# A change to a kernel

A Trainium2 kernel in Tile. Each change is traced through the code before it is run; then its result is given, and at the end why.

## The inputs

From the reference program:

~~~python
D_MODEL = 1024
BATCH = 1
SEQ = 256
DEPTH = 2
GRID_W = 64
CTX_LEN = 256
CHUNK = 128
GM_HEADS = 4
GM_HD = 64
GM_W = GM_HEADS * GM_HD
ATT_HEADS = 8
KV_HEADS = 2
HEAD_DIM = 64
Q_PER_KV = ATT_HEADS // KV_HEADS
ATT_W = ATT_HEADS * HEAD_DIM
KV_W = KV_HEADS * HEAD_DIM
WINDOW = 128
ROPE_BASE = 10000.0
SSM_HEADS = 4
SSM_HD = 64
SSM_W = SSM_HEADS * SSM_HD
SSM_GROUPS = 2
SSM_STATE = 128
BC_W = SSM_GROUPS * SSM_STATE
CONV_K = 5
XBC_W = SSM_W + 2 * BC_W
MIX_W = GM_W + ATT_W + SSM_W
IN_SIZES = (GM_W, GM_W, ATT_W, KV_W, KV_W, SSM_W, XBC_W, 2 * SSM_HEADS)
IN_W = 2 * GM_W + ATT_W + 2 * KV_W + SSM_W + XBC_W + 2 * SSM_HEADS
D_FF = 2816
N_EXPERTS = 8
TOP_K = 2
N_DENSE = (DEPTH + 1) // 2
N_MOE = DEPTH // 2
EPS = 1e-6
kernel_name = "hybrid_parallel_mixer_dit_trunk"
~~~

The reference program's inputs, by name, type and shape:

~~~text
x: float32 [1, 256, 1024]
c: float32 [1, 1024]
ctx: float32 [1, 256, 1024]
c_ctx: float32 [1024]
w_mod: float32 [2, 1024, 6144]
b_mod: float32 [2, 6144]
norm1_g: float32 [2, 1024]
norm2_g: float32 [2, 1024]
w_in: float32 [2, 1024, 2312]
w_out: float32 [2, 1024, 1024]
gm_v_g: float32 [2, 256]
gm_ws: float32 [2, 4, 128, 128]
gm_bs: float32 [2, 4, 128]
att_q_g: float32 [2, 64]
att_k_g: float32 [2, 64]
att_sink: float32 [2, 8]
ssm_conv_w: float32 [2, 5, 768]
ssm_conv_b: float32 [2, 768]
ssm_dt_bias: float32 [2, 2, 4]
ssm_a_log: float32 [2, 2, 4]
ssm_d: float32 [2, 4]
ssm_norm_g: float32 [2, 256]
ffn_w_gate: float32 [1, 1024, 2816]
ffn_w_up: float32 [1, 1024, 2816]
ffn_w_down: float32 [1, 2816, 1024]
moe_router: float32 [1, 1024, 8]
moe_w_gate: float32 [1, 8, 1024, 2816]
moe_w_up: float32 [1, 8, 1024, 2816]
moe_w_down: float32 [1, 8, 2816, 1024]
~~~

## The kernel

This version passes the check below. Parts that the changes do not touch are left out, as marked.

~~~python
import contextlib
from contextlib import ExitStack
import numpy as np
import concourse.bass as bass
import concourse.tile as tile
from concourse import mybir
F32 = mybir.dt.float32
F32R = mybir.dt.float32r
I32 = mybir.dt.int32
U32 = mybir.dt.uint32
AF = mybir.ActivationFunctionType
ALU = mybir.AluOpType
AX = mybir.AxisListType.X
PSUM = bass.MemoryType.PSUM
P = 128
D = 1024
KB = D // P
# ... lines 18 to 24 left out
NCH = NFB // 2
EPS = 1e-6
NEG = -1e30
CONV_K = 5
# ... lines 29 to 37 left out
PARAMS = {}
NPARAM = 0
for _n, _w in (("b_mod", 2 * 48), ("g1", 2 * KB), ("g2", 2 * KB), ("conv_w", 2 * 6 * CONV_K), ("conv_b", 2 * 6),
               ("qg", 2), ("kg", 2), ("ssm_d", 2 * 2), ("ssm_g", 2 * 2), ("dt_bias", 2 * 8), ("a_log", 2 * 8),
               ("sink", 2 * 8)):
    PARAMS[_n] = (NPARAM, _w)
    NPARAM += _w
# ... lines 45 to 72 left out
    row, col = (t // 64).astype(f32), (t % 64).astype(f32)
# ... lines 74 to 83 left out
def pack(inp):
# ... lines 85 to 98 left out
    par = np.zeros((P, NPARAM), f32)
# ... lines 100 to 111 left out
    for n, src in (("dt_bias", "ssm_dt_bias"), ("a_log", "ssm_a_log"), ("sink", "att_sink")):
        put(n, np.broadcast_to(a[src].reshape(1, 16), (P, 16)))
    o["params"] = par
# ... lines 115 to 134 left out
    gu = mo[:, :, 0:2].reshape(NE, NCH, 2, P, 4, 2, 256)
    for j, n in enumerate(("moe_w_gate", "moe_w_up")):
        gu[:, :, :, :, :, j] = a[n][0].reshape(NE, 2, 4, P, NCH, 256).transpose(0, 4, 1, 3, 2, 5)
    mo[:, :, 2] = a["moe_w_down"][0].reshape(NE, NCH, 2, P, D).transpose(0, 1, 3, 2, 4).reshape(NE, NCH, P, 2048)
    assert np.shares_memory(gu, mo)
    o["moe"] = mo
    return o
class Order:
# ... lines 143 to 160 left out
    def wait(self, cond):
        self.poll()
        for _ in range(200000):
# ... lines 164 to 169 left out
    def fg(self, gen):
        for _ in gen:
# ... lines 172 to 177 left out
class Weights:
    def __init__(self, net, items, nraw, nhi):
# ... lines 180 to 184 left out
        self.raw, self.hl, self.at = {}, {}, {}
        self.land, self.ready = {}, {}
        self.queue = self.splits = 0.0
    def _load(self):
        i = self.i_load
        _, src, width, _ = self.items[i]
        net = self.net
        if isinstance(src, tuple):
            _, p, c, j = src
            src = net.d["moe"][0, c, j] if p == NE - 1 else net.d["moe"][bass.ds(net.expert(p), 1), c, j].rearrange("e p f -> p (e f)")
        pool, bufs = self.ring[self.at_ring]
        self.at_ring = (self.at_ring + 1) % len(self.ring)
        t = pool.tile([P, WW if pool is net.wp else 2048], F32, tag="raw", name="wraw", bufs=bufs)
        net.nc.sync.dma_start(t[:, :width], src)
        self.raw[i] = t
        self.at[i] = net.o.clk
# ... lines 201 to 207 left out
    def _split(self, halves=2):
        i = self.i_split
        _, _, width, split = self.items[i]
# ... lines 211 to 216 left out
        if not self.half:
            n = self.nsplit % self.nhi
            self.nsplit += 1
            pool, bufs = (net.wp, 2) if n < 2 else (net.mp, self.nhi - 2)
# ... lines 221 to 227 left out
        for h in range(self.half, min(n, self.half + halves)):
            cs = slice(width // n * h, width // n * (h + 1))
            nc.scalar.activation(hi[:, cs], t[:, cs], AF.Copy)
            nc.vector.tensor_tensor(lo[:, cs], t[:, cs], hi[:, cs].bitcast(F32), op=ALU.subtract)
# ... lines 232 to 241 left out
    def _due(self, i, need):
# ... lines 243 to 245 left out
        if not net.routed:
            return net.o.clk - self.at[i] > net.LAG
        return net.o.clk > self.land[i] and net.o.clk > self.splits - net.SPLIT / 2
    def advance(self, need=-1):
        while True:
            moved = False
            while self.i_load < len(self.items) and self.i_load - min(self.raw, default=self.i_load) < self.nraw and \
                    (self.net.routed or self.items[self.i_load][0][0] not in ("gu", "dn") or self.items[self.i_load][0][1] == NE - 1):
# ... lines 254 to 274 left out
    def done(self, n=1):
        for _ in range(n):
# ... lines 277 to 285 left out
class Net:
# ... lines 287 to 291 left out
    def dump(self, name, ap, src=slice(None)):
        if name in self.dbg:
            self.nc.sync.dma_start(self.dbg[name][:, src] if src != slice(None) else self.dbg[name], ap)
    def G(self, shape=None, dt=F32, name="g"):
        return self.gp.tile(shape or [P, 512], dt, tag="g", name=name)
    def bulk(self, name):
        return self.pp.tile([P, 512], F32, tag="b", name=name, bufs=self.nb)
    def bank(self, name="ps"):
        return self.pp.tile([P, 512], F32, tag="c", name=name, bufs=self.nc_banks)
# ... lines 301 to 304 left out
    def mm(self, out, l, r, start, stop):
        n = 1
        for x in r.shape[1:]:
            n *= x
        f = 1 if (l.dtype == F32R and n >= 256) else 4
        self.o.clk += f * max(n, 64) * 0.000422 + 0.002
        self.nc.tensor.matmul(out, l, r, start=start, stop=stop)
    def tp(self, out, src, n=P):
        self.o.clk += 0.11
        ident = self.c("ident")
        self.nc.tensor.transpose(out, src, ident if n == P else ident[0:n, 0:n])
# ... lines 316 to 319 left out
    def par(self, name, a=0, b=None):
        o, w = PARAMS[name]
        return self.params[:, o + a:o + (w if b is None else b)]
    def col(self, name, i):
        o, _ = PARAMS[name]
        return self.params[:, o + i:o + i + 1]
    def rsqrt(self, ps, scale, n):
        nc = self.nc
        v, l, e = self.G(name="rs_v"), self.G(name="rs_l"), self.G(name="rs_e")
        nc.scalar.activation(v[:, :n], ps, AF.Identity, bias=self.eps, scale=scale)
        self.act_fn(l[:, :n], v[:, :n], AF.Ln)
        self.act_fn(e[:, :n], l[:, :n], AF.Exp, scale=-0.5)
# ... lines 332 to 335 left out
    def rsqrt_narrow(self, s, scale, n):
        nc = self.nc
        v, t, e = self.small([P, n], "nv"), self.small([P, n], "nl"), self.small([P, n], "ne")
        nc.vector.tensor_scalar(v, s, scale, EPS, op0=ALU.mult, op1=ALU.add)
        self.act_fn(t, v, AF.Ln)
        self.act_fn(e, t, AF.Exp, scale=-0.5)
# ... lines 342 to 360 left out
    def split(self, hi, lo, src):
        self.nc.scalar.activation(hi, src, AF.Copy)
        self.nc.vector.tensor_tensor(lo, src, hi.bitcast(F32), op=ALU.subtract)
    def mods(self, l, ns):
        ps = self.bulk("modp")
        for i, n in enumerate(ns):
# ... lines 367 to 378 left out
        rows = self.G(name="modrows")
        self.nc.scalar.activation(rows, ps, AF.Copy)
        self.o.spawn(self.mods_end(l, ns, rows), 1)
        yield
    def mods_end(self, l, ns, rows):
        nc = self.nc
        yield 0.8
        pt = self.bank("modt")
        for j in range(4):
            self.tp(pt[:, P * j:P * j + P], rows[:, P * j:P * j + P])
        m = self.modT[l]
        src = pt.rearrange("p (b g m) -> p b m g", b=4, g=4)
        for i, n in enumerate(ns):
            nc.vector.tensor_reduce(m[:, 4 * n:4 * n + 4, :], src[:, :, 2 * i:2 * i + 2, :], axis=AX, op=ALU.add)
# ... lines 393 to 396 left out
    def norm(self, l, which, xready, halves=False):
        nc = self.nc
        ps = self.pp.tile([P, 512], F32, tag="n", name="ssq", bufs=1)
# ... lines 400 to 406 left out
        last = KB - 2 if halves else KB
        for k in range(last):
# ... lines 409 to 420 left out
        sc = None
# ... lines 422 to 426 left out
        def apply(ks, s, r):
            cs = slice(256 * s, 256 * s + 256)
            for k in ks:
                u = self.G(name="nu")
                nc.vector.scalar_tensor_tensor(u[:, cs], self.xT[k][:, cs], sc[:, k, s:s + 1], r, op0=ALU.mult, op1=ALU.mult)
                sh = m[:, a + k, s:s + 1]
                hi, lo = his[k][:, cs], los[k][:, cs]
                nc.scalar.activation(hi, u[:, cs], AF.Identity, bias=sh)
                if k % 2:
                    nc.scalar.activation(u[:, cs], u[:, cs], AF.Identity, bias=sh)
                    nc.gpsimd.tensor_tensor(lo, u[:, cs], hi.bitcast(F32), op=ALU.subtract)
                else:
                    nc.vector.scalar_tensor_tensor(lo, u[:, cs], sh, hi.bitcast(F32), op0=ALU.add, op1=ALU.subtract)
        if halves:
            for s in (1, 0):
# ... lines 442 to 444 left out
                if s == 1:
# ... lines 446 to 449 left out
                    if mods_in():
                        sc = self.scales(l, which)
            if sc is None:
                yield from until(mods_in)
                sc = self.scales(l, which)
# ... lines 455 to 466 left out
        sc = self.scales(l, which)
# ... lines 468 to 472 left out
    def scales(self, l, which):
        sc = self.small([P, KB, 2], "sc")
        gain = self.par("g1" if which == 0 else "g2", KB * l, KB * l + KB)
        self.nc.vector.scalar_tensor_tensor(sc, self.modT[l][:, 24 * which + 8:24 * which + 16, :], 1.0,
                                            gain.unsqueeze(2).to_broadcast([P, KB, 2]), op0=ALU.add, op1=ALU.mult)
        return sc
# ... lines 479 to 503 left out
    def mixer_fg(self, l):
# ... lines 505 to 508 left out
        self.gvg = self.ka.tile([P, 256], F32, tag="gvg", name="gvg")
        self.gws = self.ka.tile([P, 4, P], F32, tag="gws", name="gws")
        self.gbs = self.ka.tile([P, 2, P], F32, tag="gbs", name="gbs")
        if l == 0:
            nc.sync.dma_start(self.const[:, 2 * P:], self.d["consts"][:, 2 * P:NKEEP])
            self.consta = self.ka.tile([P, NCONST - NKEEP], F32, name="consta")
# ... lines 515 to 530 left out
        for i, it in enumerate(order):
# ... lines 532 to 539 left out
    def fg_kv(self, l, act, y0):
# ... lines 541 to 543 left out
        self.nc.scalar.activation(vraw, vps, AF.Copy)
# ... lines 545 to 555 left out
    def fg_g(self, l, act, y0):
# ... lines 557 to 559 left out
        for tp in range(2):
            g = self.G(name="gv") if tp >= y0 // CTX else None
            for i in range(2):
# ... lines 563 to 566 left out
                if g is not None:
                    nc.scalar.activation(g[:, 256 * i:256 * i + 256], ps[:, :256], AF.Copy)
# ... lines 569 to 579 left out
        if all(t is not None for t in self.xbc):
# ... lines 581 to 583 left out
    def fg_u(self, l, act, y0):
        yield from self.pair(l, 0, ("gup", "gup"), act, (y0, y0))
        self.gus = self.evac("gu", y0)
        self.o.spawn(self.gmlp_s(), 2)
    def evac(self, name, y0):
        ts = []
        for j in range(2):
            t = self.G(name=name)
            self.nc.scalar.activation(t[:, y0:], self.ps[j][:, :T - y0], AF.Copy)
# ... lines 593 to 610 left out
    def outproj(self, l):
# ... lines 612 to 615 left out
        def split():
            for i in order:
# ... lines 618 to 621 left out
                self.dump(f"mix{l}_{i}", self.mix[i][:, y0:], slice(y0, T))
# ... lines 623 to 627 left out
    def outproj_fg(self, l, his, los, order, lat_only):
        o, y0 = self.o, self.y0
        o.wait(lambda: len(his) == 8)
        if lat_only:
            self.kax.close()
            self.mk = self.pools.enter_context(self.tc.tile_pool(name="mk", bufs=1, side="right", reuse_waits="tile"))
# ... lines 634 to 636 left out
        for ch in range(4):
            w = self.w.get(("wout", l, ch))
            ps = [self.bulk("op") for _ in range(2)]
# ... lines 640 to 652 left out
    def conv(self, blk, ps, c0):
# ... lines 654 to 658 left out
        nc.scalar.activation(xp[:, s0:, 2:258], ps[:, :T - c0].rearrange("p (s t) -> p s t", t=256), AF.Copy)
        acc = self.G(name="convacc")
        av = acc.rearrange("p (s t) -> p s t", t=256)[:, s0:, :]
        o = (l * 6 + blk) * CONV_K
        mid = CONV_K // 2
        nc.scalar.activation(acc[:, c0:], ps[:, :T - c0], AF.Identity, bias=self.col("conv_b", l * 6 + blk), scale=self.col("conv_w", o + mid))
        for t in (0, 1, 3, 4):
            nc.vector.scalar_tensor_tensor(av, xp[:, s0:, t:t + 256], self.col("conv_w", o + t), av, op0=ALU.mult, op1=ALU.add)
        self.xbc[blk] = acc
    def head_norm(self, ps, n, gcol):
# ... lines 669 to 674 left out
        pm = self.bank("hms")
# ... lines 676 to 680 left out
    def rope(self, dst):
        nc = self.nc
        pr = self.bank("rot")
# ... lines 684 to 698 left out
    def make_k(self, ps):
# ... lines 700 to 707 left out
        pw = self.bank("ksw")
        self.mm(pw, self.c("swap"), t, True, True)
        kd = [self.G(name=f"kd{i}") for i in range(2)]
        for kv in range(2):
            a, b = slice(64 * kv, 64 * kv + 64), slice(64 - 64 * kv, P - 64 * kv)
            nc.vector.tensor_copy(kd[kv][a, :], t[a, :])
            nc.scalar.activation(kd[kv][b, :], pw[b, :], AF.Copy)
        yield 2.0
        self.k = kd
    def make_v(self, vraw):
        yield 1.0
        pv = self.bank("vt")
# ... lines 720 to 722 left out
        self.nc.scalar.activation(vtok, pv, AF.Copy)
        yield 1.0
        self.v = vtok
    def attention(self, b):
# ... lines 727 to 731 left out
        hs = slice(8 * l + 2 * b, 8 * l + 2 * b + 2)
        def scores(s, qb):
# ... lines 734 to 737 left out
            for h in range(2):
                ps = self.pp.tile([P, 512], F32, tag="n", name="S", bufs=1) if h == self.SN else self.bank("S")
# ... lines 740 to 750 left out
            for h in range(2):
                p = self.G(name="prob")
                self.act_fn(p[:, :nk], S[h][:, :nk], AF.Exp, bias=nm[:, h:h + 1], scale=0.125, accum_out=sm[:, h:h + 1])
# ... lines 754 to 761 left out
        def turned(s, qb, pr, PT):
            nk = 256 if s == 0 else 512
            for h in range(2):
                pt = self.bank("PTp")
                for j in range(nk // P):
                    self.tp(pt[:, P * j:P * j + P], pr[h][:, P * j:P * j + P])
                for j in range(nk // 256):
                    src = pt[:, 256 * j:256 * j + 256].rearrange("p (j q) -> p j q", q=P)
                    nc.scalar.activation(PT[h][j][:, :, qb, :], src, AF.Copy)
        def values(s, PT):
            po = self.bank("pv")
# ... lines 773 to 777 left out
            nc.scalar.activation(out[:, 256 * s:256 * s + 256], po[:, :256], AF.Copy)
        units = [(s, qb) for s in range(y0 // CTX, 2) for qb in range(2)]
        pend, PT = [], None
        for i in range(len(units) + self.AD[l]):
# ... lines 782 to 784 left out
            if i >= self.AD[l]:
                (s, qb), pr = pend.pop(0)
                if qb == 0:
                    PT = [[self.G([P, 2, 2, P], name="PT") for _ in range(s + 1)] for h in range(2)]
# ... lines 789 to 794 left out
    def gmlp_v(self, act, w, t, ps):
        whi, wlo = w
        his, los = act
        ts = slice(P * t, P * t + P)
        for k in range(KB):
            ws = slice(GD * k, GD * k + GD)
# ... lines 801 to 816 left out
    def gmlp_s(self):
# ... lines 818 to 829 left out
        for b in range(2):
            gu = gus[b]
            ps = self.bank("gs")
# ... lines 833 to 840 left out
            nc.gpsimd.tensor_tensor(o[:, y0:], o[:, y0:], gu[:, y0:], op=ALU.mult)
            self.mix[b] = o
            yield 1.0
    def ssd_dt(self, dtp):
# ... lines 845 to 849 left out
        self.act_fn(z, z, AF.Exp, scale=-1.0)
# ... lines 851 to 866 left out
        ps = self.bank("acp")
# ... lines 868 to 882 left out
    def ssd(self):
# ... lines 884 to 889 left out
        for lst, src in ((xt, 0), (bt, 2)):
            for pair in range(2):
                pt = self.bank("tok")
                for t in range(2):
                    for j in range(2):
                        tb = 2 * pair + t
                        self.tp(pt[:, 256 * t + P * j:256 * t + P * j + P], xbc[src + j][:, P * tb:P * tb + P])
                g = self.G(name="tokm")
                (nc.vector.tensor_copy(g, pt) if src else nc.scalar.activation(g, pt, AF.Copy))
# ... lines 899 to 901 left out
        def scaled(src, coef, tb, d, name):
            o = self.ka.tile([P, 256], F32, tag=name, name=name, bufs=3)
            nc.gpsimd.tensor_tensor(o.rearrange("p (h e) -> p h e", e=64), tok(src, tb).rearrange("p (h e) -> p h e", e=64),
# ... lines 905 to 908 left out
        for i in range(4):
# ... lines 910 to 916 left out
            for d in range(2):
                tb = tbs[d]
                ps = self.bank("st")
                for g in range(2):
                    self.mm(ps[:, P * g:P * g + P], tok(bt, tb)[:, P * g:P * g + P], xw[d][:, P * g:P * g + P], True, True)
                S = self.ka.tile([P, 256], F32, tag="S", name="S", bufs=7)
# ... lines 923 to 929 left out
        ysb = [self.G(name="ysb") for _ in range(2)]
        for tb in range(y0 // P, TB):
            ts = slice(P * tb, P * tb + P)
            yield 0.1
            pg = self.bank("Gp")
# ... lines 935 to 937 left out
            for d in range(2):
                tri = self.c("tri_b" if d else "tri_f")
                pa = self.bank("acB")
                for h in range(4):
                    self.mm(pa[:, P * h:P * h + P], da[:, tb, 4 * d + h:4 * d + h + 1].to_broadcast([P, P]), tri, True, True)
                gm = self.ka.tile([P, 2, P], F32, tag="gmask", name="gmask", bufs=2)
# ... lines 944 to 963 left out
            py = self.bank("y")
            for b in range(2):
                for i, (a, m) in enumerate(terms):
                    for h in (2 * b, 2 * b + 1):
                        self.mm(py[64 * (h % 2):64 * (h % 2) + 64, P * b:P * b + P], a[:, 64 * h:64 * h + 64], m[:, P * h:P * h + P],
                                i == 0, i == len(terms) - 1)
            for b in range(2):
                nc.vector.scalar_tensor_tensor(ysb[b][:, ts], xbc[b][:, ts], self.col("ssm_d", 2 * l + b), py[:, P * b:P * b + P],
# ... lines 972 to 974 left out
    def ssd_gate(self):
# ... lines 976 to 986 left out
        ps = self.bank("gss")
# ... lines 988 to 995 left out
    def ffn_up(self, fs, act, mids, cuts=((0, T),)):
# ... lines 997 to 1000 left out
        for a, b in cuts:
            last = b == cuts[-1][1]
            groups = [[i] for i in range(len(fs))] if last else [list(range(len(fs)))]
            for grp in groups:
                yield from self.project([(ps[i][j][:, a:b], ws[i], lambda t, k, j=j: t[:, D * j + P * k:D * j + P * k + P], a, b - a)
                                         for i in grp for j in range(2)], act)
                if last:
# ... lines 1008 to 1016 left out
    def ffn_down(self, l, g, mids, nf):
        his, los = [m[0] for m in mids[:nf]], [m[1] for m in mids[:nf]]
        del mids[:nf]
        for ch in range(4):
            w = self.w.get(("fdn", g, ch))
            ps = [self.bulk("fd") for _ in range(2)]
# ... lines 1023 to 1047 left out
    def plan(self):
# ... lines 1049 to 1080 left out
        for g, fs in enumerate((range(9), range(9, 17), range(17, 22))):
# ... lines 1082 to 1092 left out
        for kind, p, c in self.steps():
            for i in (range(2) if kind == "gu" else (2,)):
                key = (kind, p, c, i) if kind == "gu" else (kind, p, c)
                it.append((key, ("moe", p, c, i), 2048, self.wide(p) + (p == 0)))
        return it
    def phase_a(self):
        o = self.o
        o.fg(self.mods(0, [0, 1, 2, 3]))
        for l in range(2):
# ... lines 1102 to 1104 left out
            if self.stop == f"mix{l}":
                o.drain()
                for i in range(8):
                    self.dump(f"xm{l}_{i}", self.xT[i])
# ... lines 1109 to 1116 left out
            for g, (fs, nf) in enumerate(((range(9), 8), (range(9, 17), 8), (range(17, 22), 6))):
# ... lines 1118 to 1136 left out
    def latent_norm(self, l, xready):
        nc = self.nc
        ps = self.pp.tile([P, 512], F32, tag="n", name="ssq", bufs=1)
        yield from until(lambda: all((l, j) in self.mods_done for j in range(6, 10)))
        sc, shift = self.scales(l, 1), self.modT[l][:, 24:32, :]
        self.hs = [(sc[:, k, 1:2], shift[:, k, 1:2]) for k in range(KB)]
        rt = [self.bank("rt") for _ in range(2)]
# ... lines 1144 to 1147 left out
        nc.vector.tensor_tensor(self.wr, self.wr, sc[:, :, 1:2].to_broadcast([P, KB, NE]), op=ALU.mult)
# ... lines 1149 to 1166 left out
        for t in range(2):
            nc.scalar.activation(self.hr[t], self.acc[:, t, :], AF.Copy, scale=rc[:, t:t + 1])
        self.logits = L
    def route(self):
# ... lines 1171 to 1191 left out
        for i, o in enumerate((o1, o2)):
# ... lines 1193 to 1198 left out
        pc = self.bank("pos")
        both = self.mask.rearrange("p t e -> p (t e)")
# ... lines 1201 to 1224 left out
        def places(src, name):
            d = self.once([P, 2, NE + 1], name, F32)
            h = self.once([P, 2, NE, NE], "plh")
            for t in range(2):
                nc.vector.tensor_tensor(h[:, t], src[:, t, :].unsqueeze(1).to_broadcast(sq), eq, op=ALU.mult)
# ... lines 1230 to 1233 left out
        self.gate = places(self.gatee, "gate")
        nc.vector.tensor_copy(self.gate[:, :, NE:NE + 1], self.gate[:, :, 0:1])
# ... lines 1236 to 1250 left out
    def prelude(self, l):
        nc = self.nc
        self.accset = False
        self.mod5row = self.mk.tile([P, D], F32, name="mod5row")
        self.acc = self.mk.tile([P, 2, D], F32, name="acc")
        for q in range(2):
            yield from until(lambda: (l, 10 + q) in self.mods_done)
            pt = self.bank("m5")
            for j in range(4):
                self.mm(pt[:, P * j:P * j + P], self.modT[l][:, 40 + 4 * q + j, 1:2].to_broadcast([P, P]), self.c("ident"), True, True)
            nc.scalar.activation(self.mod5row[:, 512 * q:512 * q + 512], pt, AF.Copy)
        for q in range(2):
            yield from until(lambda: all((4 * q + j, 1) in self.xready for j in range(4)))
            yield 1.5
            for t in range(2):
                pt = self.bank("xT")
                for j in range(4):
                    self.tp(pt[:, P * j:P * j + P], self.xT[4 * q + j][:, CTX + P * t:CTX + P * t + P])
                nc.scalar.activation(self.acc[:, t, 512 * q:512 * q + 512], pt, AF.Copy)
        self.accset = True
    def expert(self, p):
        if p not in self.ex_reg:
            self.ex_reg[p] = self.nc.values_load(self.regs[:, p:p + 1], engines=[mybir.EngineType.SP], min_val=0, max_val=NE - 1)
        return self.ex_reg[p]
    def gather(self, g):
        nc = self.nc
        places = self.GROUPS[g]
        m = len(places)
        wide = self.wide(places[0])
        assert len({self.slots(p) for p in places}) == 1
        ns = self.slots(places[0])
        oh = [self.mp.tile([P, 192], F32, tag="oh", name="oh", bufs=2) for _ in range(2)]
        for i, p in enumerate(places):
            for t in range(2):
                nc.vector.tensor_scalar(oh[t][:, ns * i:ns * i + ns], self.c("iota", 0, ns),
                                        self.pos0[:, t, 0:1] if p == NE - 1 else self.pos[:, t, p:p + 1], None, op0=ALU.is_equal)
        yield 1.5
        if wide:
            x = self.mp.tile([P, 2, KB, P], F32R, tag="xw", name="xw", bufs=2)
        else:
            x = self.mp.tile([P, m, KB, self.slots(places[0])], F32, name=f"xs{g}", bufs=1)
        n = m * self.slots(places[0])
        nk = min(KB, 512 // n if n != 192 else 2)
        for k in range(0, KB, nk):
            ps = self.bank("xe")
            for j in range(nk):
                for t in range(2):
                    self.mm(ps[:, n * j:n * j + n], self.hr[t][:, P * (k + j):P * (k + j) + P], oh[t][:, :n], t == 0, t == 1)
            src = ps[:, :n * nk].rearrange("p (j i s) -> p i j s", j=nk, i=m)
            h = self.mp.tile([P, nk, P], F32, tag="xsum", name="h", bufs=self.YB) if wide else None
            for j in range(nk):
                sc, sh = self.hs[k + j]
                nc.scalar.activation(h[:, j, :] if wide else x[:, :, k + j, :], src[:, 0, j, :] if wide else src[:, :, j, :], AF.Identity,
                                     scale=sc, bias=sh)
            if wide:
                self.split(x[:, 0, k:k + nk, :], x[:, 1, k:k + nk, :], h)
            yield 1.0
        for i, p in enumerate(places):
            self.xe[p] = (x[:, 0], x[:, 1]) if wide else x[:, i]
    def onehot(self, p):
        nc = self.nc
        yield from until(lambda: len(self.ohT) < 3)
        self.ohT[p] = None
        oh = self.mp.tile([P, 2, P], F32, tag="oh1", name="oh1", bufs=1)
        n = self.slots(p)
        for t in range(2):
            nc.vector.tensor_scalar(oh[:, t, :].rearrange("p (a b) -> p a b", b=n), self.c("iota", 0, n).unsqueeze(1).to_broadcast([P, P // n, n]),
                                    self.pos0[:, t, 0:1] if p == NE - 1 else self.pos[:, t, p:p + 1], None, op0=ALU.is_equal)
        yield 1.5
        pt = self.bank("ohT")
        for t in range(2):
            self.tp(pt[:, P * t:P * t + P], oh[:, t, :])
        ohT = self.mp.tile([P, 2, P], F32R, tag="ohT", name="ohT", bufs=3)
        nc.scalar.activation(ohT.rearrange("p a b -> p (a b)"), pt[:, :256], AF.Copy)
        yield 1.0
        self.ohT[p] = ohT
    SU = 4.0
    YB = 1
    NRAW, MKRAW = 4, 5
    MPRAW, HL_B, LAG, NS = 3, 2, 6.0, 2
    PIECE, LANDS, SPLIT = 2.45, 4.8, 1.15
# ... lines 1332 to 1338 stand in the diff
        out = []
        for p, counts in self.RUNS:
            n = NCH if p is not None else max(counts)
            for i in range(n):
                ns = [q.pop(0) for q, m in zip(small, counts) for _ in range(m * (i + 1) // n - m * i // n)]
                out.append(((p, i) if p is not None else None, ns))
        assert not any(small)
        return out
    def steps(self):
        pw, pn, out = None, [], []
        for w, ns in self.rounds() + [(None, [])]:
            out += [("gu", *w)] if w else []
            out += [("dn", *pw)] if pw else []
            for m in (32, 64):
                out += [("gu", *x) for x in ns if self.slots(x[0]) == m] + [("dn", *x) for x in pn if self.slots(x[0]) == m]
            pw, pn = w, ns
        return out
    def slots(self, p):
        return 32 if p == NE else min(self.CAPS[p], P)
    def wide(self, p):
        return self.slots(p) == P
    def tiled(self, ps, x, w, ws, a, z):
        m = x.shape[-1]
        n = (ws.stop - ws.start) * m // P
        for g in range(P // m):
            self.mm(ps[m * g:m * g + m, :n], x, w[:, ws.start + n * g:ws.start + n * g + n], a, z)
            if g:
                self.o.clk -= 4 * n * 0.000422
    def tiled_up(self, ps, x, w, k):
        for g in range(2):
            r = 64 * (k % 2) + 32 * g
            ws = 512 * (k % 4) + 256 * g
            self.mm(ps[r:r + 32, :256], x[:, k, :], w[:, ws:ws + 256], k < 2, k >= KB - 2)
# ... lines 1372 to 1378 stand in the diff
        for j in range(2):
            self.tp(pt[:, at + P * j:at + P * j + P], v[:, P * j:P * j + P])
    def turned(self, pt, at, m):
# ... lines 1382 to 1388 stand in the diff
        else:
            src = src.rearrange("p (j g s) -> p j g s", j=2, g=2)
        s = self.mp.tile([P, 2, m], F32, tag=f"silx{m}", name="silx", bufs=5 if m == 32 else 4)
        self.act_fn(s, src[:, :, 0, :], AF.Silu)
        self.nc.vector.tensor_tensor(s, s, src[:, :, 1, :], op=ALU.mult)
        return s
    def experts(self):
        nc, o = self.nc, self.o
        self.xe, self.ohT, self.py = {}, {}, {}
# ... lines 1398 to 1403 stand in the diff
            for x in ([w] if w else []) + ns:
                o.wait(lambda: x[0] in self.xe)
                if x in self.AHEAD:
                    o.spawn(self.gather(self.AHEAD[x]), 2)
            held, late = [], 0
            if w:
                p, c = w
                x = self.xe[p]
                if p == 0:
                    o.wait(lambda: NE in self.xe)
                ps = self.pp.tile([P, 512], F32, tag="gu", name="gu", bufs=2)
                for i in range(2):
                    t = self.w.get(("gu", p, c, i))
                    for kk in range(4):
                        k = 4 * i + kk
                        for j, (u, v) in enumerate(((x[0], t[0]), (x[1], t[0]), (x[0], t[1]))):
                            self.mm(ps, u[:, k, :], v[:, 512 * kk:512 * kk + 512], k == 0 and j == 0, k == KB - 1 and j == 2)
                    if p == 0:
                        held.append(t[2])
                        late += 1
                        self.w.hi_done()
                    else:
                        self.w.done()
                    yield
                sil = self.mp.tile([P, 256], F32, tag="sil", name="sil", bufs=1)
                self.act_fn(sil, ps[:, :256], AF.Silu)
                nc.vector.tensor_tensor(sil, sil, ps[:, 256:], op=ALU.mult)
            if pw:
                t = self.down(*pw[:4])
                if late or pw[0] == 0:
                    late += 1
                    self.w.hi_done()
                else:
                    self.w.done()
                yield
            sx = None
            if held:
                px = self.pp.tile([P, 512], F32, tag="gu", name="gux", bufs=2)
                for k in range(KB):
                    self.tiled_up(px, self.xe[NE], held[k // 4], k)
                sx = self.narrow_mid(px, 32)
                yield
            if pw and pw[0] == 0:
                self.down_rest(t[2], pw[1], pw[4])
                yield
            if late:
                self.w.done(late)
            mids = []
            for m in (32, 64):
                for p, c in ns:
                    if self.slots(p) != m:
                        continue
                    x = self.xe[p]
                    ps = self.pp.tile([P, 512], F32, tag="gu", name="gu", bufs=2)
                    for i in range(2):
                        t = self.w.get(("gu", p, c, i))
                        for k in range(4 * i, 4 * i + 4):
                            if m == 32:
                                self.tiled_up(ps, x, t, k)
                            else:
                                self.tiled(ps, x[:, k, :], t, slice(512 * (k % 4), 512 * (k % 4) + 512), k == 0, k == KB - 1)
                        self.w.done()
                        yield
                    mids.append((p, c, m, self.narrow_mid(ps, m)))
                for p, c, mx in pn:
                    if self.slots(p) == m:
                        self.down_small(p, c, mx)
                        yield
            pn = []
            if sx is not None:
                mids.insert(0, (NE, w[1], 32, sx))
            jobs = [[x, x[3]] for x in mids] + ([[None, sil]] if w else [])
            for i, x in enumerate(jobs):
                if i % 2 == 0:
                    pt = self.bank("mT" if i + 1 == len(jobs) else "mTx")
                self.turn(pt, 256 * (i % 2), x[1])
                x[1] = pt
            pw = None
            if w:
                at = 256 * ((len(jobs) - 1) % 2)
                mh = self.mp.tile([P, 256], F32R, tag="mh", name="mh", bufs=1)
                ml = self.mp.tile([P, 256], F32R, tag="ml", name="ml", bufs=1)
                self.split(mh, ml, jobs[-1][1][:, at:at + 256])
                pw = [*w, mh, ml, None]
            for i, (x, pt) in enumerate(jobs):
                if x is None:
                    continue
                p, c, m, _ = x
                mx = self.turned(pt, 256 * (i % 2), m)
                if p == NE:
                    pw[4] = mx
                else:
                    pn.append((p, c, mx))
            yield
    def down(self, p, c, mh, ml):
        a, z = c == 0, c == NCH - 1
        if a:
            self.py[p] = [self.pp.tile([P, 512], F32, tag="py", name="py", bufs=2) for _ in range(2)]
        w = self.w.get(("dn", p, c))
        for j in range(2):
            js = slice(P * j, P * j + P)
            for i, (u, v) in enumerate(((mh, w[0]), (ml, w[0]), (mh, w[1]))):
                for n in range(2):
                    ws = slice(D * j + 512 * n, D * j + 512 * n + 512)
                    self.mm(self.py[p][n], u[:, js], v[:, ws], a and j == 0 and i == 0, z and j == 1 and i == 2)
        if c == NCH - 2 and p:
            self.o.spawn(self.onehot(p), 1)
        if z and p:
            self.finished(p)
        return w
    def down_rest(self, w, c, mx):
        nc = self.nc
        ps = self.bank("pyx")
        for j in range(2):
            self.tiled(ps, mx[:, j, :], w, slice(D * j, D * j + D), j == 0, j == 1)
        if c == 0:
            self.py[NE] = self.mp.tile([P, 256], F32, name="rest", bufs=1)
            nc.vector.tensor_copy(self.py[NE], ps[:, :256])
        else:
            nc.vector.tensor_tensor(self.py[NE], self.py[NE], ps[:, :256], op=ALU.add)
        if c == NCH - 2:
            self.o.spawn(self.onehot(0), 1)
            self.o.spawn(self.onehot(NE), 1)
        if c == NCH - 1:
            self.finished(0)
    def down_small(self, p, c, mx):
        if c == 0:
            self.py[p] = self.pp.tile([P, 512], F32, tag="pys" if self.slots(p) == 64 else "pyx", name="pys", bufs=1)
        w = self.w.get(("dn", p, c))
        for j in range(2):
            self.tiled(self.py[p], mx[:, j, :], w, slice(D * j, D * j + D), c == 0 and j == 0, c == NCH - 1 and j == 1)
        self.w.done()
        if c == NCH - 2:
            self.o.spawn(self.onehot(p), 1)
        if c == NCH - 1:
# ... lines 1539 to 1545 stand in the diff
            ys = [(f[:, 1024 * n:1024 * n + 512], f[:, 1024 * n + 512:1024 * n + 1024]) for n in range(2)]
        else:
            ys = [tuple(self.mp.tile([P, 512], F32R, tag=nm, name=nm, bufs=1) for nm in ("yh", "yl"))]
        for n, (yh, yl) in enumerate(ys):
            y = self.mp.tile([P, 512], F32, tag="xsum", name="y", bufs=self.YB)
# ... lines 1551 to 1559 stand in the diff
        yield from self.finish(p, self.begin(p))
        if p == 0:
            yield from until(lambda: not self.finishing[False])
            yield from self.finish(NE, self.begin(NE))
    def begin(self, p):
        self.finishing[self.wide(p)] = True
        return self.halves(p)
    def finished(self, p):
        self.o.wait(lambda: not self.finishing[self.wide(p)])
        self.o.spawn(self.finishes(p), 1)
        self.o.poll()
    def finish(self, p, ys):
        nc = self.nc
        m = self.slots(p)
        parts = P // m
        w = 512 if m > 32 else 256
        wide = m == P
        yield max(3.0, self.w.splits - self.o.clk + 3.0)
        yield from until(lambda: self.ohT.get(p) is not None)
# ... lines 1579 to 1584 stand in the diff
            for t in range(2):
                pz = self.bank("sc")
                for i, v in enumerate(ys[g if wide else 0]):
# ... lines 1588 to 1595 stand in the diff
        self.finishing[wide] = False
    def overflow(self):
        nc, tc = self.nc, self.tc
        rv = nc.values_load(self.regs[:, 2 * NE:2 * NE + 1], min_val=0, max_val=LAT)
        with tc.If(rv > 0):
            with tc.For_i(0, NE, 1) as e:
                more = nc.values_load(self.regs[:, bass.ds(e + NE, 1)], min_val=0, max_val=LAT)
                with tc.If(more > 0):
                    self.overflow_of(bass.ds(e, 1))
            rest = nc.values_load(self.regs[:, 2 * NE + 1:2 * NE + 2], min_val=0, max_val=LAT)
            with tc.If(rest > 0):
                self.overflow_of(slice(0, 1), P)
            for t in range(2):
                nc.sync.dma_start(self.out[P * t:P * t + P, :], self.acc[:, t, :])
    def overflow_of(self, e, past=0):
        nc, hr = self.nc, self.hr
        pe = self.small([P, 2], "ope")
        ge = self.small([P, 2], "oge")
        for t in range(2):
            if past:
                nc.vector.tensor_scalar(pe[:, t:t + 1], self.pos2[:, t, e], -float(past), None, op0=ALU.add)
            else:
                nc.vector.tensor_copy(pe[:, t:t + 1], self.pos2[:, t, e])
            nc.vector.tensor_copy(ge[:, t:t + 1], self.gatee[:, t, e])
        oh = self.mp.tile([P, 2, P], F32, tag="ooh", name="ooh", bufs=1)
        for t in range(2):
            nc.vector.tensor_scalar(oh[:, t, :], self.c("iota"), pe[:, t:t + 1], None, op0=ALU.is_equal)
        pt = self.bank("oohT")
        for t in range(2):
            nc.tensor.transpose(pt[:, P * t:P * t + P], oh[:, t, :], self.c("ident"))
        ohT = self.mp.tile([P, 2, P], F32, tag="oohT", name="oohT", bufs=1)
        nc.vector.tensor_copy(ohT.rearrange("p a b -> p (a b)"), pt[:, :256])
        xe = self.mp.tile([P, KB, P], F32, tag="oxe", name="oxe", bufs=1)
        for q in range(2):
            ps = self.bank("oxp")
            for j in range(4):
                k = 4 * q + j
                for t in range(2):
                    self.mm(ps[:, P * j:P * j + P], hr[t][:, P * k:P * k + P], oh[:, t, :], t == 0, t == 1)
            for j in range(4):
                sc, sh = self.hs[4 * q + j]
                nc.scalar.activation(xe[:, 4 * q + j, :], ps[:, P * j:P * j + P], AF.Identity, scale=sc, bias=sh)
        py = [self.pp.tile([P, 512], F32, tag="py", name="py", bufs=2) for _ in range(2)]
        for c in range(NCH):
            w = []
            for i in range(3):
                t_ = self.wp.tile([P, WW], F32, tag="raw", name="wraw", bufs=self.nraw)
                nc.sync.dma_start(t_[:, 0:2048], self.d["moe"][e, c, i].rearrange("e p f -> p (e f)"))
                w.append(t_)
            ps = self.bank("ogu")
            for k in range(KB):
                self.mm(ps, xe[:, k, :], w[k // 4][:, 512 * (k % 4):512 * (k % 4) + 512], k == 0, k == KB - 1)
            s = self.mp.tile([P, 256], F32, tag="sil", name="sil", bufs=3)
            self.act_fn(s, ps[:, :256], AF.Silu)
            nc.vector.tensor_tensor(s, s, ps[:, 256:], op=ALU.mult)
            pt2 = self.bank("omT")
            for j in range(2):
                nc.tensor.transpose(pt2[:, P * j:P * j + P], s[:, P * j:P * j + P], self.c("ident"))
            m = self.mp.tile([P, 256], F32, tag="om", name="om", bufs=1)
            nc.scalar.activation(m, pt2[:, :256], AF.Copy)
            for j in range(2):
                for n in range(2):
                    self.mm(py[n], m[:, P * j:P * j + P], w[2][:, D * j + 512 * n:D * j + 512 * n + 512],
                            c == 0 and j == 0, c == NCH - 1 and j == 1)
        y = self.mp.tile([P, D], F32, tag="y", name="y", bufs=1)
        for n in range(2):
            cs = slice(512 * n, 512 * n + 512)
            nc.vector.tensor_tensor(y[:, cs], py[n], self.mod5row[:, cs], op=ALU.mult)
        for t in range(2):
            for n in range(2):
                cs = slice(512 * n, 512 * n + 512)
                pz = self.bank("osc")
                self.mm(pz, ohT[:, t, :], y[:, cs], True, True)
                nc.vector.scalar_tensor_tensor(self.acc[:, t, cs], pz, ge[:, t:t + 1], self.acc[:, t, cs],
                                               op0=ALU.mult, op1=ALU.add)
    ng = 33
    MSA, MSB = "", "pa"
    def ordered(self, engines):
        E = mybir.EngineType
        m = dict(p=E.PE, d=E.DVE, a=E.Activation, g=E.Pool, s=E.SP)
        return self.tc.manual_schedule(engines={m[x] for x in engines}) if engines else contextlib.nullcontext()
    def run(self):
        tc, nc, d = self.tc, self.nc, self.d
        self.nraw, self.nhi = self.NRAW, 2
        self.mods_done = set()
        self.table = self.last_act = None
        self.routed = False
        self.ex_reg = {}
        self.hn = None
# ... lines 1685 to 1698 stand in the diff
                self.nsink = self.ka.tile([P, 16], F32, name="nsink")
                nc.scalar.dma_start(self.csil, d["cT"])
                self.act_fn(self.csil, self.csil, AF.Silu)
                nc.scalar.dma_start(self.params, d["params"])
                nc.scalar.dma_start(self.const[:, :2 * P], d["consts"][:, :2 * P])
                nc.vector.memset(self.eps, EPS)
                self.act_fn(self.acoef, self.par("a_log"), AF.Exp)
                nc.vector.tensor_scalar(self.acoef, self.acoef, -1.0, None, op0=ALU.mult)
                nc.vector.tensor_scalar(self.nsink, self.par("sink"), -1.0, None, op0=ALU.mult)
                self.gb = self.kax.enter_context(tc.tile_pool(name="act", bufs=2 * KB))
                self.xpp = self.kax.enter_context(tc.tile_pool(name="xp", bufs=2))
                self.xT = [self.G(name=f"xT{k}") for k in range(KB)]
                for k in range(KB):
                    nc.scalar.dma_start(self.xT[k], d["xT"][:, k, :])
                self.o.spawn(self.norm(0, 0, {(k, s) for k in range(KB) for s in range(2)}), 1)
                with self.ordered(self.MSA):
                    self.phase_a()
                self.kax.close()
                if self.stop in ("mix0", "ffn0", "mix1"):
                    return
                self.route()
            self.nc_banks = 2
            with tc.tile_pool(name="psB", bufs=2, space=PSUM, reuse_waits="tile") as self.pp, \
                    tc.tile_pool(name="mp", bufs=2, reuse_waits="tile") as self.mp:
                self.w.nhi, self.w.nsplit = self.HL_B, 2
                self.w.more(self.mp, self.MPRAW)
                with self.ordered(self.MSB):
                    self.o.fg(self.experts())
                    self.o.drain()
            with tc.tile_pool(name="psC", bufs=2, space=PSUM) as self.pp, tc.tile_pool(name="ov", bufs=1) as self.mp:
                self.overflow()
def build(tc, d, out, dbg=None, stop=None):
    Net(tc, d, out, dbg, stop).run()
def kernel(**inputs):
    import concourse.bacc as bacc
    from concourse.bass_utils import run_bass_kernel_spmd
    nc = bacc.Bacc("TRN2", target_bir_lowering=False, num_devices=1)
    arrays, aps = {}, {}
    for name, a in pack(inputs).items():
        arrays[f"in_{name}_dram"] = a
        aps[name] = nc.dram_tensor(f"in_{name}_dram", a.shape, mybir.dt.from_np(a.dtype), kind="ExternalInput").ap()
    out = nc.dram_tensor("out_0_dram", (LAT, D), F32, kind="ExternalOutput").ap()
    with tile.TileContext(nc) as tc:
        build(tc, aps, out)
    r = run_bass_kernel_spmd(nc, [arrays], core_ids=[0])
    return r.results[0]["out_0_dram"].reshape(1, LAT, D)
~~~

## The check

Each version is built for the chip and then run in the instruction-level simulator with its race detector on. The run must end, and the outputs must be finite and agree with the reference within bounds. A version can fail by a data race, a semaphore race, a deadlock, NaN or inf, wrong values, a read of memory that it has not written, or a refusal by the build. The simulator fills memory that was never written with NaN and refuses most reads of bytes that still belong to an earlier tile. Tile gives a tile its slot at its first write; tiles of one tag take their slots in the order in which the code first writes them, while other ready work may be reordered; a deadlock over slots is found when the kernel is built.

## Change 1, to the kernel above

~~~diff
--- before.py
+++ after.py
@@ -1332,7 +1332,7 @@
     CAPS = (160, 128, 128, 64, 64, 64, 32, 32)
     GROUPS = ((7,), (1,), (3, 4, 5), (0,), (6, NE), (2,))
     AHEAD = {(7, 2): 1, (7, 3): 2, (1, 6): 3, (1, 8): 4, (0, 6): 5}
-    RUNS = ((None, (4, 0)), (1, (6, 11)), (0, (6, 11)), (2, (4, 11)), (None, (2, 0)))
+    RUNS = ((None, (4, 0)), (1, (2, 14)), (0, (10, 5)), (2, (2, 14)), (None, (4, 0)))
     SMALL = ((7, 6), (3, 4, 5))
     def rounds(self):
         small = [[(p, c) for p in ps for c in range(NCH)] for ps in self.SMALL]
@@ -1372,7 +1372,7 @@
             if g or k % 2:
                 self.o.clk -= 4 * 256 * 0.000422
     def narrow_mid(self, ps, m):
-        v = self.mp.tile([P, 256], F32, tag=f"mid{m}", name="mid", bufs=2 if m == 32 else 1)
+        v = self.mp.tile([P, 256], F32, tag=f"mid{m}", name="mid", bufs=2)
         self.nc.scalar.activation(v, ps[:, :256], AF.Copy)
         return v
     def turn(self, pt, at, v):
@@ -1382,7 +1382,7 @@
         src = pt[:, at:at + 256]
         if m == 32:
             v = src.rearrange("p (j r c) -> p j r c", j=2, r=2)
-            src = self.mp.tile([P, 2, 64], F32, tag="sum32", name="sum32", bufs=2)
+            src = self.mp.tile([P, 2, 64], F32, tag="sum32", name="sum32", bufs=1)
             self.nc.scalar.activation(src, v[:, :, 0, :], AF.Copy)
             self.nc.vector.tensor_tensor(src, src, v[:, :, 1, :], op=ALU.add)
             src = src.rearrange("p j (g s) -> p j g s", g=2)
@@ -1398,6 +1398,9 @@
         self.finishing = [False, False]
         self.ndone = 0
         self.last = self.steps()[-1][1]
+        self.mod5part = self.mp.tile([P, 256], F32, name="mod5part", bufs=1)
+        for g in range(4):
+            nc.gpsimd.tensor_copy(self.mod5part[32 * g:32 * g + 32, :], self.mod5row[32 * g:32 * g + 32, 256 * g:256 * g + 256])
         o.spawn(self.gather(0), 2)
         pw, pn = None, []
         for w, ns in self.rounds() + [(None, [])]:
@@ -1539,7 +1542,6 @@
             self.finished(p)
     def halves(self, p):
         nc, m = self.nc, self.slots(p)
-        parts = P // m
         w = 512 if m > 32 else 256
         if m == P:
             f = self.mp.tile([P, 2, KB, P], F32R, tag="xw", name="fin", bufs=2).rearrange("p a k s -> p (a k s)")
@@ -1551,9 +1553,12 @@
             if m == P:
                 nc.vector.tensor_tensor(y, self.py[p][n], self.mod5row[:, 512 * n:512 * n + 512], op=ALU.mult)
             else:
-                for g in range(parts):
-                    rows = slice(m * g, m * g + m)
-                    nc.vector.tensor_tensor(y[rows, :w], self.py[p][rows, :w], self.mod5row[rows, w * g:w * g + w], op=ALU.mult)
+                if m == 32:
+                    nc.vector.tensor_tensor(y[:, :w], self.py[p][:, :w], self.mod5part, op=ALU.mult)
+                else:
+                    for g in range(2):
+                        rows = slice(m * g, m * g + m)
+                        nc.vector.tensor_tensor(y[rows, :w], self.py[p][rows, :w], self.mod5row[rows, w * g:w * g + w], op=ALU.mult)
             self.split(yh[:, :w], yl[:, :w], y[:, :w])
         return ys
     def finishes(self, p):
@@ -1579,6 +1584,26 @@
         ohT = self.ohT[p]
         if p == self.last:
             yield from until(lambda: self.ndone == NE)
+            pz = [self.bank("sc") if g % 2 else self.pp.tile([P, 512], F32, tag="gu", name="scl", bufs=2) for g in range(4)]
+            for t in range(2):
+                for i, v in enumerate(ys[0]):
+                    for g in range(4):
+                        rows = slice(m * g, m * g + m)
+                        self.mm(pz[g][:, w * t:w * t + w], ohT[rows, t, :], v[rows, :w], i == 0, i == 1)
+            for g in range(4):
+                for t in range(2):
+                    cs, z = slice(w * g, w * g + w), pz[g][:, w * t:w * t + w]
+                    if t == 0:
+                        nc.vector.scalar_tensor_tensor(self.acc[:, t, cs], z, self.gate[:, t, p:p + 1], self.acc[:, t, cs],
+                                                       op0=ALU.mult, op1=ALU.add)
+                    else:
+                        v = self.mp.tile([P, 256], F32, tag=f"mid{32 if g % 2 else 64}", name="part", bufs=2)
+                        nc.scalar.activation(v, z, AF.Copy, scale=self.gate[:, t, p:p + 1])
+                        nc.gpsimd.tensor_tensor(self.acc[:, t, cs], self.acc[:, t, cs], v, op=ALU.add)
+                    if g % 2:
+                        cs = slice(w * (g - 1), w * g + w)
+                        (nc.scalar if t else nc.sync).dma_start(self.out[P * t:P * t + P, cs], self.acc[:, t, cs])
+            return
         for g in range(D // w):
             cs = slice(w * g, w * g + w)
             rows = slice(0, P) if wide else slice(m * g, m * g + m)
@@ -1588,8 +1613,6 @@
                     self.mm(pz[:, :w], ohT[rows, t, :], v[rows, :w], i == 0, i == 1)
                 nc.vector.scalar_tensor_tensor(self.acc[:, t, cs], pz[:, :w], self.gate[:, t, p:p + 1], self.acc[:, t, cs],
                                                op0=ALU.mult, op1=ALU.add)
-                if p == self.last:
-                    nc.sync.dma_start(self.out[P * t:P * t + P, cs], self.acc[:, t, cs])
                 yield 1.0
         del self.ohT[p]
         self.ndone += 1
@@ -1685,14 +1708,14 @@
         with tc.tile_pool(name="keep", bufs=1) as keep, ExitStack() as self.pools, ExitStack() as self.kax, tc.tile_pool(name="sm", bufs=2) as self.sp, \
                 tc.tile_pool(name="w", bufs=2) as self.wp:
             self.const = keep.tile([P, NKEEP], F32, name="const")
-            self.params = keep.tile([P, NPARAM], F32, name="params")
-            self.eps = keep.tile([P, 1], F32, name="eps")
             self.modT = [None, keep.tile([P, 48, 2], F32, name="modT1")]
             self.wr = keep.tile([P, KB, NE], F32, name="wr")
             self.nb, self.nc_banks = 4, 3
             self.w = Weights(self, self.plan(), self.nraw, self.nhi)
             with tc.tile_pool(name="psA", bufs=4, space=PSUM) as self.pp, tc.tile_pool(name="g", bufs=self.ng) as self.gp:
                 self.ka = self.kax.enter_context(tc.tile_pool(name="keepA", bufs=1))
+                self.params = self.ka.tile([P, NPARAM], F32, name="params")
+                self.eps = self.ka.tile([P, 1], F32, name="eps")
                 self.csil = self.ka.tile([P, KB, 38], F32, name="csil")
                 self.modT[0] = self.ka.tile([P, 48, 2], F32, name="modT0")
                 self.acoef = self.ka.tile([P, 16], F32, name="acoef")
~~~

### Trace

1. The hunks, in order.
- `RUNS`: new per-round counts of 32-slot and 64-slot chunks; touches rounds, `mids`, `jobs`, banks "c".
- `narrow_mid`: tag `mid64` goes from 1 to 2 slots.
- `turned`: tag `sum32` goes from 2 slots to 1.
- `experts`: new tile `mod5part` [128, 256] in `mp`, four GpSimd copies from `mod5row`.
- `halves`: `parts` removed; for m == 32 one multiply with `mod5part`; for m == 64 a loop over 2.
- `finish`, `p == self.last`: four PSUM tiles (tags "c" and "gu"), 16 matmuls, accumulation into `acc`, `part` tiles under tags `mid32`/`mid64`, four output DMAs, early `return`.
- The old output DMA in the generic loop is removed.
- `params` and `eps` move from `keep` to `ka`.

2. `RUNS` totals. NCH: D_FF 2816 in chunks of 256 gives 11, agreeing with the old counts 4+6+6+4+2 = 22 = 2×11 and 33 = 3×11. New small[0]: 4+2+10+2+4 = 22. New small[1]: 14+5+14 = 33. `assert not any(small)` holds and no pop hits an empty list.

3. Per-round counts. With m = 14, n = 11, `14*(i+1)//11 - 14*i//11` over i = 0..10 gives 1,1,1,2,1,1,1,2,1,1,2. So rounds 3, 7, 10 of runs 1 and 2 carry two 64-slot chunks. Both `mid64` tiles are written by `narrow_mid` before either is read by `turn`. With one slot the second write would wait on a later reader; `bufs=2` closes that. With m = 2 the 32-slot chunks fall at i = 5 and 10. Round 10 has one 32, two 64 and the wide job: 4 jobs, `pt` taken at i = 0 and 2, two banks of tag "c" with `nc_banks = 2`. In run 0, m = 10 gives at most one 32-slot chunk per round, plus `sx`: two `mid32` tiles live, two slots. m = 5 gives 64-slot chunks at i = 2,4,6,8,10: jobs NE, 32, 64, wide = 4, two banks again.

4. `silx64` has 4 slots. Two from the previous round sit in `pn` and are read by `down_small` before the two new ones are written in `turned`: at most 4. `silx32`: two previous plus two new, 5 slots. Both fit.

5. `py` lifetimes. Tag "pyx" bufs 1: place 7 takes chunks 0..3 in the first run, 4,5 in run 1, 6..10 in run 0 rounds 1..5; place 6 starts at round 6. Chunk (7,10) is brought down in round 6 and calls `finished`, which spawns and polls; (6,0) is brought down in round 7 and takes the slot. The reads of `py[7]` come from `begin` at the start of `finishes`, whose emission depends on `Order`, which is left out. Tag "pys": in run 1 cumulative 14*(i+1)//11 is 10 after i = 7, 11 after i = 8, so (3,10) is round 8 and (4,0) round 9, separate rounds. Place 4 gets 3 in run 1, 5 in run 0, 3 in run 2 (i = 0,1,2), and (5,0) starts at i = 3. No handover falls inside one round.

6. `AHEAD` triggers: (7,2), (7,3), (1,6), (1,8), (0,6) all still occur. Group 2 = (3,4,5) is spawned at (7,3), before run 1 needs place 3. Group 4 = (6, NE) is spawned at (1,8), before run 0. Each `o.wait(x[0] in self.xe)` has its gather spawned earlier.

7. `sum32` with one slot: each tile is written by ACT, added by DVE, read by the Silu and the multiply inside the same `turned` call, before the next is written. ACT order: copy A, Silu A, copy B; copy B waits for DVE's multiply of A, which needs only Silu A. No cycle forms.

8. `mod5part`. `mod5row` is fully written in `prelude` (two 512-column halves, all partitions) and lives in `mk`. Both operands are SBUF, so GpSimd is legal. Source and destination share start partition 32g. The four copies cover rows 0..127 and write disjoint rows, none reading another's output. Row block g holds columns 256g..256g+255, the same values the old loop read. In `halves` the inputs are `py[p][:, :256]` (PSUM for 6 and 7, SBUF `rest` for NE) and `mod5part`, both starting at partition 0: at most one PSUM input, no quadrant mismatch. For m = 64, `parts` was 128/64 = 2, equal to `range(2)`.

9. `self.last`. The final run is (None, (4,0)); the last step is "dn" of (6,10), so p = 6, m = 32, w = 256, matching `range(4)`. Finishers before it: 7,1,3,4,5,0,2,NE = 8 = NE, so `ndone == NE` is reachable.

10. The new matmuls. `pz` = gu, c, gu, c: four tiles live, two slots per tag, four banks. Could a tile of either tag still be held by a later reader? All "gu" tiles are read by Silu or `narrow_mid`; all "c" tiles by `turned` or earlier finishers that have counted into `ndone`. Each g is a row tile (K = 32 at partition 32g). The Trainium skill, "PSUM — Partial Sum Buffer", says different row tiles must not write one bank together; each g has its own tile, hence bank. Start flags in one bank: t = 0 start, t = 0 accumulate, t = 1 start, t = 1 accumulate. The t = 1 start clears bits, not data, after group t = 0 has ended; MATMULs complete in program order per the Trainium skill, "TensorE: Matmul & The Clock Gate". Columns 0..255 keep their sums. Operands are F32R `ohT` and `yh`/`yl`, sliced as in the generic loop.

11. Evacuation. For each g DVE reads `pz[g][:, 0:256]` and ACT reads `pz[g][:, 256:512]`: two engines, one bank. Is this a collision? Both accesses are within one tile, and Tile serialises same-bank pairs of two engines within a tensor; `reuse_waits` on the pool concerns slot reuse. ACT's `scale` is a [128,1] SBUF slice of `gate`. `part` is [128,256] F32 with `bufs=2`, agreeing with both `mid` tags after hunk 2. The GpSimd add is SBUF only, each core on its own partitions. Result: acc + gate×z for both t.

12. Output. At g = 1, `cs` = 0..512; at g = 3, 512..1024; for each t, after both column blocks of that t are updated. All 256×1024 outputs are written once, from SP and ACT queues, without cast. The early `return` skips `del ohT`, `ndone` and `finishing`, which nothing after place 6 waits on.

13. `params` and `eps` in `ka`, released at `kax.close()` in `outproj_fg` when `lat_only`. Does anything read them later? `latent_norm` calls `scales(l, 1)`, which reads `par("g2")`, and its line 1144–1166 region may use `rsqrt_narrow` (immediate EPS) or `rsqrt` (`self.eps`). `latent_norm` first waits for mods (l, 6..9); `mods_end` lines 393–396 are left out and may add `b_mod`. `latent_norm` uses `self.acc` from `mk`, opened right after the close, so its tail runs after it. `scales` comes at its head, and whether that precedes the close depends on where it is spawned, which is left out. `prelude` allocates from `mk`, so it starts after the close and then waits for mods 10, 11. The printed lines do not fix the order of the `params` reads against the close.

14. Space: `mp` gains 1 KiB (`mod5part`) + 1 KiB (`mid64`) − 512 B; `keep` loses about 1 KiB (NPARAM = 260 floats = 1040 B, plus `eps`). Net growth is under 1 KiB; the total cannot be formed.

15. Weighing. No printed line shows a certain fault. The riskiest new access is the pair of DVE and ACT reads of one `pz` bank, closed by both lying in one tile, with `pz = [...] for g in range(4)` separating the row tiles. The open risks are a read of `params` after `kax.close()`, slot order under the manual PE/ACT schedule, and SBUF room, all decided by omitted lines. The forecast is a pass.

Verdict before the run: it passes the check (chance of passing: 60 in 100).

### Result

The version passed the check. It also gave the right result on a Trainium2 chip.

## Why change 1 passed

A near version failed with a data race:

~~~text
PsumBankConflict: PSUM bank conflict (core 0): PE WRITE(sc_12776) and the earlier PE WRITE(sc_12776) both use PSUM bank 3, partitions 0-31, and nothing orders them: the earlier instruction is PE instruction #7069 and engine PE is only synchronized with PE instructions through #7068. PSUM collision: two Tensor Engine matmuls from different row tiles (stationary operands at SBUF partitions 0 and 32, tiling mode 32x128) write the same PSUM bank quadrant (partitions 0-127 and 0-127) without ordering. The PE array runs different row tiles of one tiling mode concurrently; on trn2 this is NRT error 1004 (PSUM_COLLISION) at 4 or more fp32 columns per matmul and silently wrong sums at 1-2 columns.
[cut]
~~~

From that version to this one:

~~~diff
--- before.py
+++ after.py
@@ -1585,15 +1585,23 @@
         if p == self.last:
             yield from until(lambda: self.ndone == NE)
+            pz = [self.bank("sc") if g % 2 else self.pp.tile([P, 512], F32, tag="gu", name="scl", bufs=2) for g in range(4)]
             for t in range(2):
-                pz = [self.bank("sc") if t else self.pp.tile([P, 512], F32, tag="gu", name="sc", bufs=2) for _ in range(2)]
                 for i, v in enumerate(ys[0]):
-                    for g in range(parts):
-                        rows, at = slice(m * g, m * g + m), w * g % 512
-                        self.mm(pz[w * g // 512][:, at:at + w], ohT[rows, t, :], v[rows, :w], i == 0, i == 1)
-                for h, z in enumerate(pz):
-                    cs = slice(512 * h, 512 * h + 512)
-                    nc.vector.scalar_tensor_tensor(self.acc[:, t, cs], z, self.gate[:, t, p:p + 1], self.acc[:, t, cs],
-                                                   op0=ALU.mult, op1=ALU.add)
-                    (nc.scalar if h else nc.sync).dma_start(self.out[P * t:P * t + P, cs], self.acc[:, t, cs])
+                    for g in range(4):
+                        rows = slice(m * g, m * g + m)
+                        self.mm(pz[g][:, w * t:w * t + w], ohT[rows, t, :], v[rows, :w], i == 0, i == 1)
+            for g in range(4):
+                for t in range(2):
+                    cs, z = slice(w * g, w * g + w), pz[g][:, w * t:w * t + w]
+                    if t == 0:
+                        nc.vector.scalar_tensor_tensor(self.acc[:, t, cs], z, self.gate[:, t, p:p + 1], self.acc[:, t, cs],
+                                                       op0=ALU.mult, op1=ALU.add)
+                    else:
+                        v = self.mp.tile([P, 256], F32, tag=f"mid{32 if g % 2 else 64}", name="part", bufs=2)
+                        nc.scalar.activation(v, z, AF.Copy, scale=self.gate[:, t, p:p + 1])
+                        nc.gpsimd.tensor_tensor(self.acc[:, t, cs], self.acc[:, t, cs], v, op=ALU.add)
+                    if g % 2:
+                        cs = slice(w * (g - 1), w * g + w)
+                        (nc.scalar if t else nc.sync).dma_start(self.out[P * t:P * t + P, cs], self.acc[:, t, cs])
             return
         for g in range(D // w):
~~~

The riskiest place is the new `p == self.last` block in `finish`. With `m` = 32, `rows = slice(m * g, m * g + m)` starts `ohT[rows, t, :]` at partitions 0, 32, 64, 96, so each `g` is a different row tile and each writes all 128 output partitions. The deciding rule stands in the message and in the Trainium skill, "PSUM — Partial Sum Buffer", which agree: different row tiles of one tiling mode must not write one PSUM bank quadrant unless something orders them.

The near version wrote to `pz[w * g // 512]`. With `w` = 256 that index is 0, 0, 1, 1, so `g` = 0 and 1 shared one tile at columns 0 and 256. That is the pair in the message: two PE writes to `sc_12776`, stationary operands at partitions 0 and 32.

The passing version builds `pz` with `for g in range(4)` and writes `pz[g][:, w * t:w * t + w]`: one bank per row tile, and the two `t` that share a bank come from the same row tile. The kept generic loop takes a new `self.bank("sc")` for each `g` and `t`, so there too no two row tiles share one tile; the tag has two slots, and a bank passes to the next row tile only once its earlier tile has been read. Within a bank, the `t` = 1 start clears written-bits only after group `t` = 0 has ended.

The trace in hindsight. Step 10 decided it: one tile, hence one bank, per row tile `g`. Step 15 ranked the DVE and ACT reads of one bank riskiest; the near version's fault was the row-tile writes.

Step 14's figures hold. It says "Net growth is under 1 KiB": `mp` grows 1024 + 1024 − 512 = 1536 B, and the net against `keep` (about 1 KiB freed) is about half a KiB. Step 10's list of readers is too short: "gu" tiles are also read by the DVE multiply in `experts`, and "c" tiles also by `gather`, `onehot`, `down_rest` and the `split` of the wide job. All of these reads are emitted before the new block, which waits for `ohT[p]` and for `ndone == NE`, so the step's conclusion stands.

Steps 5 and 13 rested on left-out lines (`Order`, the place of `kax.close()` against the `params` reads). The build and both runs settle the doubts on `params`, slot order and SBUF room.

To carry over. When matmuls with stationary operands at different 32-partition row starts are issued back to back, evaluate the PSUM tile index for each one and check that no two row tiles of one tiling mode land in one bank quadrant with nothing ordering them, even at disjoint columns.
